# A change to a kernel

A Trainium2 kernel in raw Bass. Each change is traced through the code before it is run; then its result is given, and at the end why.

## The inputs

From the reference program:

~~~python
D_MODEL = 1024
BATCH = 1
SEQ = 256
DEPTH = 2
N_A_LAYERS = DEPTH // 2
N_B_LAYERS = DEPTH - N_A_LAYERS
MIX_W = D_MODEL
MEM_LEN = 256
MEM_HEADS = 4
MEM_HEAD_DIM = 64
MEM_W = MEM_HEADS * MEM_HEAD_DIM
SEQ_MIX_W = MIX_W - MEM_W
HGRN_EXPAND = 128
HGRN_HEADS = SEQ_MIX_W // HGRN_EXPAND
HGRN_DK = HGRN_EXPAND
HGRN_DV = SEQ_MIX_W // HGRN_HEADS
HGRN_CHUNK = 64
SB_HEAD_DIM = 64
SB_HEADS = SEQ_MIX_W // SB_HEAD_DIM
SB_BLOCK = 128
A_IN_W = 4 * SEQ_MIX_W + MEM_W
B_IN_W = SEQ_MIX_W + MEM_W
N_GROUPS = 4
EXPERTS_PER_GROUP = 4
N_EXPERTS = N_GROUPS * EXPERTS_PER_GROUP
TOP_K_IN_GROUP = 2
D_EXPERT = 256
DEEPNORM_ALPHA = (2 * DEPTH) ** 0.25
DEEPNORM_BETA = (8 * DEPTH) ** -0.25
LN_EPS = 1e-5
RMS_EPS = 1e-6
DEPTH_2 = 1
N_MIXERS = 2
N_ATTN_LAYERS = (DEPTH_2 + N_MIXERS - 1) // N_MIXERS
N_SSM_LAYERS = DEPTH_2 // N_MIXERS
ATTN_HEAD_DIM = 64
ATTN_HEADS = D_MODEL // ATTN_HEAD_DIM
Q_BLOCK = 128
SSM_EXPAND = 2
SSM_D_INNER = SSM_EXPAND * D_MODEL
SSM_HEAD_DIM = 64
def setup_inputs(seed=0):
    out = dict(first_inputs(seed))
    for name, value in second_inputs(seed + 1).items():
        if name != "x":
            out[name + "_2"] = value
    return out
def setup_inputs(seed=0):
    import zlib
    import numpy as np
    out = dict(_drawn_inputs(seed))
    spreads = {}
    factors = {'mem': 3.185,
     'a_gnorm': 8.0,
     'w_mem_kv': 3.141,
     'b_group': 8.0,
     'b_router': 8.0,
     'ln_mix_b_2': 2.844,
     'ffn_conv_b_2': 8.0,
     'ln_ffn_b_2': 2.956,
     'ple_b_gate_2': 24.108}
    for name, (base, spread) in spreads.items():
        noise = np.random.default_rng([zlib.crc32(name.encode()), seed]).standard_normal(out[name].shape)
        drawn = base * np.exp(spread * noise) if base else spread * noise
        out[name] = __import__('jax').numpy.asarray(drawn.astype(out[name].dtype))
    for name, factor in factors.items():
        out[name] = (out[name] * factor).astype(out[name].dtype)
    return out
~~~

## The kernel

This version passes the check below. Parts that the changes do not touch are left out, as marked.

~~~python
import math
from contextlib import ExitStack
import concourse.bass as bass
from concourse import mybir
F32 = mybir.dt.float32
F32R = mybir.dt.float32r
I32 = mybir.dt.int32
I8 = mybir.dt.int8
ALU = mybir.AluOpType
ACT = mybir.ActivationFunctionType
AX = mybir.AxisListType.X
P = 128
D = 1024
T = 256
TB = T // P
KC = D // P
SEQ_W = 768
# ... lines 18 to 36 left out
HALF = 2048
RING = 4
# ... lines 39 to 45 left out
AT = {}
_at = 0
for _name, _k in _sizes:
    AT[_name] = _at
    _at += _k
HALVES = _at
SLABS = 3 * RING
# ... lines 53 to 62 left out
GU_AT = [STREAM.index(("G", 2 * _p, 0)) for _p in range(PAIRS)]
DN_AT = [STREAM.index(("D", 2 * _p, 0)) for _p in range(PAIRS)]
def fills(h):
    return h // RING + 1 + (len(STREAM) // SLABS) * sum(h >= AT[e] for e in ("E0", "E1"))
def kept_at(layer, s):
    base = AT[f"E{layer}"]
    if s < RING:
        return "raw", (base + s) % RING
    j, part = divmod(s - RING, 2)
    return ("hi", "lo")[part], (base + j) % RING
def landed_at(layer, n):
    turn, s = divmod(n, SLABS)
    if s >= RING:
        return 32 * (len(STREAM) // SLABS * layer + turn + 1)
    base, slot = AT[f"E{layer}"], (AT[f"E{layer}"] + s) % RING
    return 32 * (sum(h % RING == slot for h in range(base)) + len(STREAM) // SLABS * layer + turn + 1)
def both(n):
    return n - n % 2 + 2
def slab_freed(part, h):
    for layer in range(2):
        j = h - AT[f"E{layer}"]
        if 0 <= j < RING:
            s = {"raw": j, "hi": RING + 2 * j, "lo": RING + 2 * j + 1}[part]
            return len(STREAM) * layer + both(len(STREAM) - SLABS + s)
    return None
GATE_TILES = [(0, 0, 512), (0, 512, 512), (1, 0, 512), (1, 512, 256), (1, 768, 256)]
GATE_BANK = [0, 1, 2, 3, 5]
LAST_WIDTH = GATE_TILES[-1][2]
NATIVE = [AT["B_V"], AT["B_V"] + 1, AT["C_V"], AT["C_V"] + 1]
SETS = {"x": 0, "mem": 2, "O0": 4, "L1": 6, "L3": 10, "p": 14, "L4": 15, "L5": 19}
O_ROWS = {1: ((0, 1, 6, 7), (2, 3, 4, 5)), 2: ((0, 1, 2, 3), (4, 5, 6, 7))}
UNITS = {}
_order = []
def _unit(name, h, n, banks, who):
    UNITS[name] = (h, n, banks, who)
    _order.append(name)
for _j in range(3):
    _unit(f"A_Q{_j}", AT["A_Q"] + _j, 1, [_j], "a")
for _j in range(3):
    _unit(f"A_F{_j}", AT["A_F"] + _j, 1, [(3 + _j) % 4], "v")
for _j, _w in enumerate("aaa"):
# ... lines 104 to 111 left out
_unit("B_V0", AT["B_V"], 2, [0, 2], "av")
_unit("B_V1", AT["B_V"] + 2, 1, [1], "v")
for _j, _name in enumerate(("B_K0", "B_Q0", "B_QM", "B_K1", "B_Q1", "B_K2", "B_Q2")):
# ... lines 115 to 117 left out
for _j in range(2):
    _unit(f"C_V{_j}", AT["C_V"] + 2 * _j, 2, [_j, 2 + _j], "av")
# ... lines 120 to 124 left out
def drained_by(name, who):
    upto = _order[:_order.index(name) + 1]
    return sum(who in UNITS[u][3] for u in upto)
def free_waits(name):
    i = _order.index(name)
    last = {}
# ... lines 131 to 134 left out
class Tally:
    def __init__(self, eng, sem):
        self.eng, self.sem, self.n, self.dyn = eng, sem, 0, None
# ... lines 138 to 141 left out
    def settle(self, but=0):
        n = self.n - but
        self.eng.wait_ge(self.sem, n if self.dyn is None else self.dyn + n)
# ... lines 145 to 152 left out
def build(nc, a, out, FAST_LIMIT=SLOTS):
    ctx = ExitStack()
    with ctx:
# ... lines 156 to 159 left out
        def over(name, of, shape, dt=F32, at=0):
            return nc.alloc_sbuf_tensor_at(name, shape, dt, offset=starts[of] + 4 * at)
        sems = {}
        def sem(name):
            if name not in sems:
                sems[name] = ctx.enter_context(nc.semaphore(name))
            return sems[name]
        raw = sb("raw", [P, RING, HALF])
        w_hi = sb("w_hi", [P, RING, HALF], F32R)
        w_lo = sb("w_lo", [P, RING, HALF], F32R)
        x_res = sb("x_res", [P, TB, D])
        xt = sb("xt", [P, 2, KC, T], F32R)
        xt_hi, xt_lo = xt[:, 0, :, :], xt[:, 1, :, :]
# ... lines 173 to 187 left out
        before = sb("before", [P, P])
# ... lines 189 to 198 left out
        ln_fm = sb("ln_fm", [P, 2, 2, KC])
# ... lines 200 to 202 left out
        f_w = sb("f_w", [P, KC, 2, 16], F32R)
# ... lines 204 to 218 left out
        hi_as_raw = over("hi_as_raw", "w_hi", [P, RING, HALF])
        lo_as_raw = over("lo_as_raw", "w_lo", [P, RING, HALF])
        x_slots = [over("x_slots0", "mt_hi", [P, KC, T]), over("x_slots1", "mt_lo", [P, KC, T])]
        ht = over("ht", "ht_hi", [P, 2, 2, T])
        y_parts = [[over(f"y_{part}{i}", of, [P, 2, 512], F32R, at) for part, at in (("hi", a0), ("lo", a0 + 1024))]
                   for i, (of, a0) in enumerate((("arena", 2048), ("arena", 4096), ("mixed", 0), ("xt", 0), ("xt", 2048)))]
        psum = ctx.enter_context(nc.psum_tensor("psum", [P, 8, 512], F32))
        def ar(at, *dims):
            n = 1
            for d in dims:
                n *= d
            v = arena[:, at:at + n]
            if len(dims) == 2:
                v = v.rearrange("p (a b) -> p a b", a=dims[0])
            elif len(dims) == 3:
                v = v.rearrange("p (a b c) -> p a b c", a=dims[0], b=dims[1])
            return v
# ... lines 236 to 241 stand in the diff
        x_hi, x_lo = (t[:].rearrange("p (b k) t -> p b (k t)", b=TB) for t in (xt_hi, xt_lo))
        xt_raw = ar(0, KC, T)
        bias_sb, bias_fox = ar(1536, P), ar(1664, P)
        logits_t = ar(8192, T)
        pl_bias = ar(7680, D)
        p_in_t = ar(8704, TB, 256)
        pp = [mem_k[:].rearrange("p l c t -> p (l c t)"), mem_v[:].rearrange("p l m c -> p (l m c)")]
        raw_in = [sem(f"raw_in{i}") for i in range(RING)]
# ... lines 250 to 253 left out
        hi_split = sem("hi_split")
        lo_split = sem("lo_split")
        half_used = sem("half_used")
        drained_a, drained_v = sem("drained_a"), sem("drained_v")
        tr_done, tr_hi, tr_lo = sem("tr_done"), sem("tr_hi"), sem("tr_lo")
# ... lines 259 to 261 left out
        def w_half(h, part):
            return part[:, h % RING, :]
        slab_in = [sem(f"slab_in{i}") for i in range(SLABS - RING)]
        slab_used = sem("slab_used")
        def slab(layer, n):
            part, slot = kept_at(layer, n % SLABS)
            return {"raw": raw, "hi": hi_as_raw, "lo": lo_as_raw}[part][:, slot, :]
        def slab_sem(layer, n):
            part, slot = kept_at(layer, n % SLABS)
            return raw_in[slot] if part == "raw" else slab_in[n % SLABS - RING]
# ... lines 272 to 277 left out
        def _(sp):
            def send(slot, dst_src):
                for dst, src in dst_src:
                    sp.dma_start(dst, src).then_inc(raw_in[slot], 16)
            def fm(w, col):
                v = w.rearrange("(k p) n -> p k n", p=P)[:, :, col:col + 256]
                return lambda r: [(r.rearrange("p (k n) -> p k n", k=8)[:, 4 * i:4 * i + 4, :],
                                   v[:, 4 * i:4 * i + 4, :]) for i in range(2)]
# ... lines 286 to 289 left out
            def tm_rows(w, col, ks):
                v = w.rearrange("(k p) n -> p k n", p=P)[:, :, col:col + 512]
                return lambda r: [(r.rearrange("p (k n) -> p k n", k=4)[:, 2 * i:2 * i + 2, :],
                                   v[:, ks[2 * i]:ks[2 * i] + 2, :]) for i in range(2)]
            def rows(w, chunk):
                v = w.rearrange("(k p) n -> p k n", p=P)[:, chunk:chunk + 2, :]
                return lambda r: [(r.rearrange("p (k n) -> p k n", k=2)[:, i, :], v[:, i, :]) for i in range(2)]
            h = 0
            def put(make):
                nonlocal h
                if h >= RING:
# ... lines 301 to 306 stand in the diff
                h += 1
            def experts(layer):
                base = AT[f"E{layer}"]
                assert h == base
                gate_up = a["gate_up"][layer]
                wd = a["w_down"][layer].rearrange("e (k p) n -> e p k n", p=P)
                for n, (kind, e, half) in enumerate(STREAM):
                    s = n % SLABS
                    if layer == 0 and n == SLABS - 2:
                        sp.wait_ge(sem("counted"), 2)
                    if n >= SLABS:
                        sp.wait_ge(slab_used, len(STREAM) * layer + both(n - SLABS))
                    elif s < RING:
                        sp.wait_ge(lo_split, base - RING + s + 1)
                    else:
                        sp.wait_ge(half_used, base - RING + (s - RING) // 2 + 1)
                    r, landed = slab(layer, n), slab_sem(layer, n)
                    if kind == "G":
                        for i in range(2):
                            cs = slice(HALF // 2 * i, HALF // 2 * i + HALF // 2)
                            sp.dma_start(r[:, cs], gate_up[e, half, :, cs]).then_inc(landed, 16)
                    else:
                        v = r.rearrange("p (k n) -> p k n", k=2)
                        for i in range(2):
                            sp.dma_start(v[:, i, :], wd[e, :, i, :]).then_inc(landed, 16)
            def gains(g, b, n):
                if n:
                    sp.wait_ge(ln_done, 4 * n)
# ... lines 335 to 342 stand in the diff
                    .then_inc(sem(f"x_in{c}"), 16)
                sp.dma_start(*first[c]).then_inc(raw_in[0] if c else sem("first_in"), 16)
# ... lines 345 to 354 stand in the diff
            put(fm(wa, 4 * SEQ_W))
            for half in range(2):
                put(fm(a["w_mem_kv"][0], MEM_W * half))
            put(fm(a["w_mem_kv"][1], MEM_W))
            for layer in range(2):
                if layer:
                    for half in range(2):
                        put(tm(a["w_kv_shared"], SEQ_W, half))
                    put(fm(a["w_kv_shared"], SEQ_W + 512))
                    for j in range(3):
                        put(fm(a["w_kv_shared"], 256 * j))
                        put(fm(a["b_w_in"][0], 256 * j))
                        if j == 0:
                            put(fm(a["b_w_in"][0], SEQ_W))
                    for half in range(2):
                        for j in range(2):
                            put(tm_rows(a["w_o"][1], 512 * j, O_ROWS[1][half]))
                else:
                    for half in range(2):
                        for j in range(2):
                            put(tm(a["w_o"][0], 512 * j, half))
                    put(fm(a["w_mem_kv"][1], 0))
                    sp.wait_ge(sem("mixed_ready"), 4)
                gains(a["ln_mix_g"][layer], a["ln_mix_b"][layer], 2 * layer)
                experts(layer)
            sp.dma_start(p_in_t, a["p_2"][0, 0].rearrange("(b p) d -> p b d", p=P)).then_inc(p_in, 16)
            wc = a["attn_w_in_2"][0]
            for j in range(2):
                for half in range(2):
                    put(tm(wc, 2 * D + 512 * j, half))
            for j in range(4):
                put(fm(wc, 256 * j))
                put(fm(wc, D + 256 * j))
            for half in range(2):
                for j in range(2):
                    put(tm(a["attn_w_out_2"][0], 512 * j, half))
            put(rows(a["ple_w_proj_2"][0], 0))
            gains(a["ln_mix_g_2"][0], a["ln_mix_b_2"][0], 4)
            sp.wait_ge(sem("logits"), 1)
# ... lines 394 to 407 left out
            for n, (b, at, width) in enumerate(GATE_TILES):
                sp.wait_ge(sem("result"), n + 1)
                cs = slice(at, at + width)
                sp.dma_start(out_v[:, b, cs], x_res[:, b, cs]).then_inc(out_in, 16)
            sp.wait_ge(out_in, 16 * len(GATE_TILES))
# ... lines 413 to 424 left out
        def _(pool):
# ... lines 426 to 455 left out
            pool.nop().then_inc(consts, 1)
# ... lines 457 to 469 left out
            pool.nop().then_inc(consts, 1)
# ... lines 471 to 480 left out
            pool.nop().then_inc(sem("r_sums_in"), 1)
# ... lines 482 to 561 left out
        def small_parts(part):
            return [(f_w[:, :, part, :], small_w[:, 2, 0:128].rearrange("p (k e) -> p k e", k=KC))]
        @block.tensor
        def _(pe):
            def mm(o, l, r, start, stop, skip=False):
                return pe.matmul(o, l, r, start=start, stop=stop, skip_group_check=skip)
# ... lines 568 to 574 left out
            def nothing(share):
                pass
            def fm_half(name, xh, xl, s=None, after=nothing):
                h, _, banks, _ = UNITS[name]
                free(name)
                if h:
                    pe.wait_ge(lo_split, h + 1)
# ... lines 582 to 595 stand in the diff
                                  n == 2 * KC - 1 and i == 2, skip=True)
# ... lines 597 to 602 stand in the diff
                    tm256_block(name, b, xh, xl, after)
            def tm256_block(name, b, xh, xl, after=nothing, ks=range(KC)):
                h, _, banks, _ = UNITS[name]
                pe.wait_ge(lo_split, h + 1)
                wh, wl = (w_half(h, w).rearrange("p (k n) -> p k n", k=8) for w in (w_hi, w_lo))
                for k in ks:
                    ts = slice(P * b, P * b + P)
                    for i, (x, w) in enumerate(passes(xh[:, k, ts], xl[:, k, ts], wh[:, k, :], wl[:, k, :])):
                        last = mm(psum[:, banks[0], 256 * b:256 * b + 256], x, w,
                                  b == 0 and k == 0 and i == 0, b == 1 and k == KC - 1 and i == 2, skip=True)
                    if (b, k) == (1, KC - 1):
                        last.then_inc(half_used, 1)
                    after((KC * b + k + 1) / (2 * KC))
            def tm_half(h, half, banks, xh, xl, after=nothing):
                pe.wait_ge(lo_split, h + 1)
                wh, wl = (w_half(h, w).rearrange("p (k n) -> p k n", k=4) for w in (w_hi, w_lo))
                for b in range(TB):
                    for kk in range(4):
                        k = 4 * half + kk
                        ts = slice(P * b, P * b + P)
                        for i, (x, w) in enumerate(passes(xh[:, k, ts], xl[:, k, ts], wh[:, kk, :], wl[:, kk, :])):
                            last = mm(psum[:, banks[b], :], x, w, k == 0 and i == 0, k == KC - 1 and i == 2)
                        if (b, kk) == (1, 3):
                            last.then_inc(half_used, 1)
                        after((4 * b + kk + 1) / 8)
            def tm_block(h, half, b, bank, xh, xl, fresh=True):
                pe.wait_ge(lo_split, h + 1)
                wh, wl = (w_half(h, w).rearrange("p (k n) -> p k n", k=4) for w in (w_hi, w_lo))
                ts = slice(P * b, P * b + P)
                for kk in range(4):
                    k = 4 * half + kk
                    for i, (x, w) in enumerate(passes(xh[:, k, ts], xl[:, k, ts], wh[:, kk, :], wl[:, kk, :])):
                        last = mm(psum[:, bank, :], x, w, fresh and k == 0 and i == 0, k == KC - 1 and i == 2,
                                  skip=True)
                if b:
                    last.then_inc(half_used, 1)
# ... lines 639 to 641 left out
            def mark(banks):
                for bank in banks:
                    mm(psum[:, bank, :], zeros_r[:], zeros_r[:].rearrange("p (o n) -> p o n", o=1)
                       .to_broadcast([P, 4, P]), True, True, skip=True).then_inc(sem("marked"), 1)
            def turn(s, src, chunk0, n=4):
                if s >= 2:
                    pe.wait_ge(tr_lo, s - 1)
                bank = 4 + 2 * (s % 2)
                for c in range(n):
                    for b in range(TB):
                        k = chunk0 + c
                        last = pe.transpose(psum[:, bank + c // 2, T * (c % 2) + P * b:T * (c % 2) + P * b + P],
                                            src[:, b, P * k:P * k + P], ident[:])
                last.then_inc(tr_done, 1)
            def turn_block(s, n, b):
                pe.wait_ge(tr_lo, s)
                for k in range(KC):
                    if k % 4 == 0:
                        pe.wait_ge(ln_done, 4 * n + 2 * b + k // 4 + 1)
                    last = pe.transpose(turned(b)[:, k // 4, k % 4, :], x_res[:, b, P * k:P * k + P], ident[:])
                    if k % 4 == 3:
                        last.then_inc(tr_done, 1)
            def turn_part(s, n, b, c):
                pe.wait_ge(tr_lo, s)
                pe.wait_ge(ln_done, 4 * n + 2 * b + c + 1)
                for k in range(4 * c, 4 * c + 4):
                    last = pe.transpose(turned(b)[:, c, k % 4, :], x_res[:, b, P * k:P * k + P], ident[:])
# ... lines 669 to 675 stand in the diff
                              half == 1 and kk == 3, skip=True)
                    if kk == 3:
                        last.then_inc(sem("native_used"), 1)
                    after(kk)
            def keep_busy(n, bank):
                for _ in range(n):
                    mm(psum[:, bank, :], zeros_r[:], zeros_r[:].rearrange("p (o n) -> p o n", o=1)
                       .to_broadcast([P, 4, P]), True, True)
            def split_ready(s):
                pe.wait_ge(tr_lo, s + 1)
            def turn_p():
# ... lines 687 to 690 left out
                                            p_in_t[:, b, P * c:P * c + P], ident[:])
                last.then_inc(tr_done, 1)
            pe.wait_ge(consts, 1)
            keep_busy(9, 4)
            pe.wait_ge(consts, 2)
            pe.wait_ge(sem("x_in0"), 16)
# ... lines 697 to 706 stand in the diff
            for j in range(3):
                fm_half(f"A_F{j}", xt_hi, xt_lo)
            pe.wait_ge(tr_lo, 4)
            def a_step(st):
                p, i = divmod(st, STEPS)
                if i <= len(LEVELS):
                    pe.wait_ge(sem("x_ready"), decayed(st))
                else:
                    pe.wait_ge(drained_a, drained_by(f"A_Q{p}", "a"))
# ... lines 716 to 733 left out
            for n, h in enumerate(A_HALVES):
# ... lines 735 to 798 left out
            def project(s):
                base = AT["O0"]
# ... lines 801 to 818 left out
            def project_chunks(layer, ks, b, js=(0, 1)):
                at, chunks = (0, B_CHUNK) if layer == 1 else (8, list(range(KC)))
                order = O_ROWS[layer][0] + O_ROWS[layer][1]
                for j in js:
                    for k in ks:
# ... lines 824 to 826 left out
                        pe.wait_ge(lo_split, h + 1)
                        pe.wait_ge(sem("unit_taken"), at + chunks.index(k) + 1)
# ... lines 829 to 834 left out
                        if b and kk == 3:
                            last.then_inc(half_used, 1)
# ... lines 837 to 869 left out
            def experts(layer):
                s = {n: sem(f"{n}{layer}") for n in MOE_SEMS}
                base = AT[f"E{layer}"]
# ... lines 873 to 941 left out
                def part(p, c, b):
# ... lines 943 to 947 left out
                def close_sums():
                    for c in range(2):
                        part(PAIRS - 2, c, 0)
                    for c in range(2):
                        part(PAIRS - 1, c, 0).then_inc(sem("moe_done"), 1)
# ... lines 953 to 958 left out
                    for c in range(2):
                        part(PAIRS - 3, c, 1).then_inc(sem("moe_done"), 1)
# ... lines 961 to 1009 left out
                def hooks(p):
                    g = p // 2
                    def after(k):
                        if k != 2:
                            return
                        if p == 0 and layer == 0:
                            pe.wait_ge(drained_a, drained_by("MK1", "a"))
                        if p == 1:
                            pe.wait_ge(s["perm_out"], 1)
                        if p % 2 == 0:
                            gates_of(g)
                        turn_perm(p)
                        if p == 1:
                            pe.wait_ge(h_ready, pair_of(layer, 1))
                        if p < 2:
                            gather_two(p)
                        else:
                            scatter(p - 2, range(TB) if p - 2 < PAIRS - HELD else range(1))
                        if p:
                            pe.wait_ge(s["gates_out"], g + 1)
                            pe.wait_ge(s["perm_out"], p + 1)
                            turn_h(p - 1)
                        if p > 1 and g < GROUPS - 1:
                            gather_two(p)
# ... lines 1034 to 1160 left out
            def middle(u):
# ... lines 1162 to 1167 left out
                for hh in range(2):
                    o, sp = psum[:, slot(u) + hh, :], b_s[:, p % 2, hh, :]
# ... lines 1170 to 1238 left out
            def fox_scores(p):
# ... lines 1240 to 1250 left out
                for hh in range(2):
                    h = 2 * p + hh
                    mm(o[hh][:, 0:384], c_pick[:, h:h + 1].to_broadcast([P, P]), c_rows,
                       False, False, skip=True)
# ... lines 1255 to 1285 left out
            def row_block(h, b, xh, xl, bank, first, last_one, after=nothing):
                pe.wait_ge(lo_split, h + 1)
# ... lines 1288 to 1299 left out
                if b:
                    last.then_inc(half_used, 1)
# ... lines 1302 to 1322 left out
            def up_pair(j, h, i=None):
                for q in range(2):
                    pe.wait_ge(lo_split, h + q + 1 if i is None else i * 4 + (h + q + 1))
# ... lines 1326 to 1333 left out
                    last.then_inc(half_used, 1)
# ... lines 1335 to 1347 left out
            def gate_tile(n, after=nothing):
# ... lines 1349 to 1351 left out
                for k in range(KC):
                    h = AT["PG"] + 2 * (at // 512) + k // 4
                    if k % 4 == 0:
                        split_ready(SETS["L5"] + 2 * b + k // 4)
                        pe.wait_ge(lo_split, h + 1)
                    ws = slice(at % 512, at % 512 + width)
                    wh, wl = (w_half(h, w).rearrange("p (k n) -> p k n", k=4)[:, k % 4, ws] for w in (w_hi, w_lo))
                    for i, (x, w) in enumerate(passes(xt_hi[:, k, ts], xt_lo[:, k, ts], wh, wl)):
                        last = mm(o, x, w, k == 0 and i == 0 and n < len(GATE_TILES) - 1, k == KC - 1 and i == 2,
                                  skip=True)
# ... lines 1362 to 1377 left out
        def _(act):
            own = Tally(act, sem("act_own"))
            done = [0]
            def fn(o, i, f, **kw):
                return act.activation(o, i, f, **kw)
            limit = [AT["E0"]]
            def round_to(upto):
                while done[0] < min(upto, limit[0]):
                    h = done[0]
                    act.wait_ge(raw_in[h % RING], 32 * fills(h))
                    if h >= RING:
                        act.wait_ge(half_used, h - RING + 1)
                    if slab_freed("hi", h):
                        act.wait_ge(slab_used, slab_freed("hi", h))
                    fn(w_half(h, w_hi), w_half(h, raw), ACT.Copy).then_inc(hi_split, 1)
                    done[0] += 1
            def used(h):
                round_to(h + 1 + AHEAD)
                act.wait_ge(half_used, h + 1)
            def split_set(s):
                act.wait_ge(tr_done, s + 1)
                dst, c0 = (mt_hi, 4 * (s - 2)) if s in (2, 3) else (xt_hi, 4 * (s % 2))
                fn(dst[:, c0:c0 + 4, :].rearrange("p k t -> p (k t)"),
                   psum[:, 4 + 2 * (s % 2):6 + 2 * (s % 2), :].rearrange("p b n -> p (b n)"), ACT.Copy)\
                    .then_inc(tr_hi, 1)
            def split_block(s, b):
                for c in range(2):
                    act.wait_ge(tr_done, s + 2 * b + c + 1)
                    fn(of_block(xt_hi, b)[:, c, :, :], turned(b)[:, c, :, :], ACT.Copy).then_inc(tr_hi, 1)
            def copy_unit(name, dst, bank, scale=1.0, f=ACT.Copy):
                used(UNITS[name][0] + UNITS[name][1] - 1)
                fn(dst, psum[:, bank, 0:dst.free_size()], f, scale=scale).then_inc(drained_a, 1)
            def set_sum(b, j, alpha):
# ... lines 1411 to 1422 stand in the diff
            act.dma_start(r_bias[:], a["r_bias"].rearrange("(o l) e -> o l e", o=1).to_broadcast([P, 2, 20]))\
                .then_inc(small_in, 16)
            act.dma_start(f_bias[:], a["attn_b_f_2"].to_broadcast([P, 16])).then_inc(small_in, 16)
            act.dma_start(conv[:], a["conv"]).then_inc(small_in, 16)
            act.dma_start(ln_fm[:], a["ln_fm"]).then_inc(small_in, 16)
            act.dma_start(gain[:, 0, 0:SEQ_W], a["a_gnorm"].to_broadcast([P, SEQ_W])).then_inc(gnorm_in, 16)
            round_to(3)
            def pair(v, p):
                return v[:, 2 * p:2 * p + 2, :].rearrange("p h t -> p (h t)")
            for j in range(3):
                copy_unit(f"A_Q{j}", pair(hq, j), UNITS[f"A_Q{j}"][2][0], f=ACT.Silu)
            act.preload_act_table_set("natural_log_exp_and_others")
            split_set(2)
            split_set(3)
            act.wait_ge(small_in, 96)
            for v, w in small_parts(0):
                last = fn(v, w, ACT.Copy)
# ... lines 1440 to 1519 left out
            def experts(layer):
                base = AT[f"E{layer}"]
# ... lines 1522 to 1532 left out
                def round_x(b):
                    act.wait_ge(ln_done, 8 * layer + 2 * b + 2)
                    act.wait_ge(half_used, AT[f"O{layer}"] + 4)
                    fn(x_hi[:, b, :], x_res[:, b, :], ACT.Copy).then_inc(sem("x_rounded"), 1)
# ... lines 1537 to 1565 left out
                def round_y(p, cs=range(2)):
                    for c in cs:
# ... lines 1568 to 1571 left out
                        fn(y_of(p)[0][:, c, :], psum[:, Y_BANK[c], :], ACT.Copy).then_inc(s["y_hi"], 1)
# ... lines 1573 to 1588 left out
                def dense_path():
# ... lines 1590 to 1594 left out
                    for p in range(PAIRS):
# ... lines 1596 to 1605 left out
                        for e in range(2):
                            last = fn(ht[:, e, :, :], psum[:, 4 + e, :].rearrange("p (f t) -> p f t", f=2), ACT.Copy)
                        last.then_inc(ht_ready, 1)
                    round_to(base + 2)
                for r, bank in enumerate(FIRST_BANKS):
# ... lines 1611 to 1615 left out
                for b in range(TB):
                    fn(psum[:, 2 * b:2 * b + 2, :], x_res[:, b, :].rearrange("p (c n) -> p c n", c=2), ACT.Copy)
                limit[0] = (AT["E1"], HALVES)[layer]
                with act.If(load > FAST_LIMIT):
                    dense_path()
                    done[0] = base
                with act.Else():
                    short_path()
            act.wait_ge(half_used, AT["MV1"] + 1)
            fn(mem_v[:, 1, :, :].rearrange("p m c -> p (m c)"), psum[:, 3, :], ACT.Copy).then_inc(drained_a, 1)
            act.wait_ge(sem("mixed_ready"), 3)
            set_sum(1, 0, ALPHA)
            act.wait_ge(drained_a, drained_by("MV1", "a"))
            set_sum(1, 1, ALPHA)
            split_set(5)
            round_to(AT["O0"] + 6)
            experts(0)
            def split_first(s, base):
                for c in range(2):
# ... lines 1635 to 1641 stand in the diff
                split_other(s)
                round_to(base + 4)
            def split_other(s):
                for c in range(2):
                    act.wait_ge(tr_done, s + 2 + c + 1)
                    fn(of_block(xt_hi, 1)[:, c, :, :], turned(1)[:, c, :, :], ACT.Copy).then_inc(tr_hi, 1)
            split_first(SETS["L1"], AT["B_V"])
            copy_unit("B_V0", mixed[:, 0, 0:512], 0)
            round_to(AT["B_KQ"] + 5)
            def first(u):
# ... lines 1652 to 1673 left out
            def out_high(at, u, chunk):
                act.wait_ge(sem("unit_out"), at + u + 1)
                fn(mt_hi[:, chunk, :], psum[:, slot(u), 0:T], ACT.Copy).then_inc(sem("unit_hi"), 1)
# ... lines 1677 to 1705 left out
            act.wait_ge(tr_done, SETS["p"] + 1)
            fn(ht_hi[:, 0, :, :].rearrange("p k t -> p (k t)"), psum[:, 7, :], ACT.Copy).then_inc(tr_hi, 1)
            act.wait_ge(sem("c_turned"), 1)
            fn(c_rows[:, 0:P], psum[:, 6, 0:P], ACT.Copy)
            fn(c_rows[:, P:384], psum[:, 6, 0:T], ACT.Copy).then_inc(sem("c_split"), 1)
# ... lines 1711 to 1722 left out
            def fox_pt(p):
# ... lines 1724 to 1726 left out
                fn(c_pt[:, p % 2, :, :], psum[:, slot(p):slot(p) + 2, 0:384], ACT.Copy).then_inc(sem("fox_pt"), 1)
# ... lines 1728 to 1759 left out
            act.wait_ge(half_used, AT["PP"] + 1)
            pp_copy(1)
            def ff_pair(j, i=None):
# ... lines 1763 to 1767 left out
                else:
                    hh = h + 3
                    act.wait_ge(raw_in[hh % RING], at(32 * fills(hh), 32))
                    act.wait_ge(half_used, at(hh - RING + 1, 4))
                    fn(w_half(hh, w_hi), w_half(hh, raw), ACT.Copy).then_inc(hi_split, 1)
                    act.wait_ge(half_used, at(h + 1, 4))
# ... lines 1774 to 1787 left out
                else:
                    hh = h + 4
                    act.wait_ge(raw_in[hh % RING], at(32 * fills(hh), 32))
                    act.wait_ge(half_used, at(hh - RING + 1, 4))
                    fn(w_half(hh, w_hi), w_half(hh, raw), ACT.Copy).then_inc(hi_split, 1)
                act.wait_ge(sem("ff_conv"), at(j + 1, 2))
                fn(ff_g[:, j % 2, :], ff_t[:, j % 2, :], ACT.Gelu).then_inc(sem("ff_gelu"), 1)
                act.wait_ge(half_used, at(h + 2, 4))
# ... lines 1796 to 1802 left out
            def row_round(j):
                if j >= 4:
                    act.wait_ge(half_used, AT["DN"] + j - 3)
                q = 2 * (j % 4)
                fn(mt_hi[:, q:q + 2, :].rearrange("p k t -> p (k t)"), ff_a[:, 2 * j:2 * j + 2, :]
                   .rearrange("p k t -> p (k t)"), ACT.Copy).then_inc(sem("fa_hi"), 1)
# ... lines 1809 to 1833 left out
        def _(dve):
            own = Tally(dve, sem("dve_own"))
            done = [0]
            def split_half(h, up):
                dve.wait_ge(hi_split, up)
                return dve.tensor_tensor(w_half(h, w_lo), w_half(h, raw), w_half(h, w_hi).bitcast(F32),
                                         ALU.subtract).then_inc(lo_split, 1)
            limit = [AT["E0"]]
            def split_to(upto):
                while done[0] < min(upto, limit[0]):
                    h = done[0]
                    if h >= RING:
                        dve.wait_ge(half_used, h - RING + 1)
# ... lines 1847 to 1850 left out
            def used(h, ahead=AHEAD):
                split_to(h + 1 + ahead)
                dve.wait_ge(half_used, h + 1)
            def rest(o, whole, hi):
                return dve.tensor_tensor(o, whole, hi.bitcast(F32), ALU.subtract)
            def split_set(s):
                dve.wait_ge(tr_hi, s + 1)
                if s in (2, 3):
                    hi, lo, c0 = mt_hi, mt_lo, 4 * (s - 2)
                else:
                    hi, lo, c0 = xt_hi, xt_lo, 4 * (s % 2)
                flat = "p k t -> p (k t)"
                rest(lo[:, c0:c0 + 4, :].rearrange(flat),
                     psum[:, 4 + 2 * (s % 2):6 + 2 * (s % 2), :].rearrange("p b n -> p (b n)"),
                     hi[:, c0:c0 + 4, :].rearrange(flat)).then_inc(tr_lo, 1)
            def split_block(s, b):
                for c in range(2):
                    dve.wait_ge(tr_hi, s + 2 * b + c + 1)
                    rest(of_block(xt_lo, b)[:, c, :, :], turned(b)[:, c, :, :], of_block(xt_hi, b)[:, c, :, :])\
                        .then_inc(tr_lo, 1)
            def copy_unit(name, dst, bank, scale=None, ahead=AHEAD):
                used(UNITS[name][0] + UNITS[name][1] - 1, ahead)
                src = psum[:, bank, 0:dst.free_size()]
                if scale is None:
                    ins = dve.tensor_copy(dst, src)
                else:
                    ins = dve.tensor_scalar(dst, src, scale, None, ALU.mult)
                ins.then_inc(drained_v, 1)
            def pair(v, p):
                return v[:, 2 * p:2 * p + 2, :].rearrange("p h t -> p (h t)")
            dve.wait_ge(consts, 3)
# ... lines 1882 to 1893 stand in the diff
                .then_inc(sem("both_ready"), 1)
            own.link(dve.tensor_tensor(c_pick[:], ident[:, 0:16], ident[:, 32:48], ALU.add))
            dve.tensor_scalar(c_pick[:], c_pick[:].bitcast(F32), -1.0, None, ALU.mult)\
                .then_inc(sem("pick_ready"), 1)
            split_to(AT["A_F"] + 3)
            split_set(2)
            split_set(3)
            dve.wait_ge(small_h, 1)
            for (lo, whole), (hi, _) in zip(small_parts(1), small_parts(0)):
                last = rest(lo, whole, hi)
            last.then_inc(small_l, 1)
            def forget(j):
                if j:
                    dve.wait_ge(sem("g_ready"), j)
                dve.wait_ge(half_used, AT["A_F"] + j + 1)
# ... lines 1909 to 1947 left out
            def a_scale(st):
# ... lines 1949 to 1953 left out
                dve.wait_ge(drained_a, drained_by(f"A_Q{p}", "a"))
# ... lines 1955 to 1997 left out
            for n, h in enumerate(A_HALVES):
# ... lines 1999 to 2005 left out
                if 3 * n < N_STEPS <= 3 * n + 3:
                    dve.wait_ge(drained_a, drained_by("A_IG2", "a"))
                    dve.wait_ge(gnorm_in, 16)
                    dve.tensor_tensor(hg[:], hg[:], gain[:, 0, 0:SEQ_W].rearrange("p (o n) -> p o n", o=1)
                                      .to_broadcast([P, TB, SEQ_W]), ALU.mult).then_inc(sem("gate_ready"), 1)
# ... lines 2011 to 2062 left out
            def norm(n, eps, ready, then, between=0, upto=0, scaled=0):
                first = 3 + 2 * n
# ... lines 2065 to 2074 left out
                def shift(b):
                    dve.wait_ge(rstd_ready, first + b + 1)
# ... lines 2077 to 2100 left out
            def expert_norm(n, ready, s, base):
                first = 3 + 2 * n
                for b in range(TB):
# ... lines 2104 to 2115 left out
                    dve.wait_ge(rstd_ready, first + b + 1)
# ... lines 2117 to 2122 left out
                for c in range(2):
                    dve.wait_ge(tr_hi, s + 2 + c + 1)
                    rest(of_block(xt_lo, 1)[:, c, :, :], turned(1)[:, c, :, :], of_block(xt_hi, 1)[:, c, :, :])\
                        .then_inc(tr_lo, 1)
                split_to(base + 2)
                for c in range(2):
                    rest(of_block(xt_lo, 0)[:, c, :, :], x_plain[:, 4 * c:4 * c + 4, :], of_block(xt_hi, 0)[:, c, :, :])\
                        .then_inc(tr_lo, 1)
            def projected(layer):
                def ready(b, c=0):
# ... lines 2133 to 2136 left out
                    else:
                        dve.wait_ge(half_used, h + 4)
# ... lines 2139 to 2148 left out
            def mix_norm(layer):
                n, ready = 2 * layer, projected(layer)
                sum_seen = sem("sum_seen")
                def measure(b):
                    for c in range(2):
                        dve.bn_stats(stats[:, b, c, :], psum[:, 2 * b + c, :]).then_inc(sum_seen, 1)
                    dve.nop().then_inc(drained_v, 1)
# ... lines 2156 to 2177 left out
                def rest_x(b):
                    dve.wait_ge(sem("x_rounded"), 2 * layer + b + 1)
                    rest(x_lo[:, b, :], x_res[:, b, :], x_hi[:, b, :]).then_inc(sem("x_rest"), 1)
# ... lines 2181 to 2206 left out
            def choose(layer):
# ... lines 2208 to 2219 left out
                dve.nop().then_inc(sem("chosen"), 1)
# ... lines 2221 to 2231 left out
            def weigh(layer):
# ... lines 2233 to 2243 left out
                dve.nop().then_inc(sem("gated"), 1)
            def experts(layer):
                base = AT[f"E{layer}"]
# ... lines 2247 to 2331 left out
            def out_low(at, u, chunk):
                dve.wait_ge(sem("unit_hi"), at + u + 1)
                rest(mt_lo[:, chunk, :], psum[:, slot(u), 0:T], mt_hi[:, chunk, :]).then_inc(sem("unit_taken"), 1)
# ... lines 2335 to 2378 left out
            rest(c_rows[32:48, P:384], psum[32:48, 6, 0:T], c_rows[32:48, P:384]).then_inc(sem("c_split"), 1)
            dve.wait_ge(tr_hi, SETS["p"] + 1)
            rest(ht_lo[:, 0, :, :].rearrange("p k t -> p (k t)"), psum[:, 7, :],
                 ht_hi[:, 0, :, :].rearrange("p k t -> p (k t)")).then_inc(tr_lo, 1)
# ... lines 2383 to 2415 left out
            dve.nop().then_inc(sem("ff_free"), 2)
            norm(4, LN_EPS, projected(2), then=SETS["L4"])
            split_to(AT["UP"] + 3)
            def ff_pair(j, i=None):
# ... lines 2420 to 2427 left out
                else:
                    hh = h + 3
                    dve.wait_ge(half_used, at(hh - RING + 1, 4))
# ... lines 2431 to 2446 left out
                if i is None:
                    split_to(h + 2 + AHEAD)
                    dve.wait_ge(half_used, h + 2)
                else:
                    hh = h + 4
                    dve.wait_ge(half_used, at(hh - RING + 1, 4))
                    split_half(hh, at(hh + 1, 4))
                    dve.wait_ge(half_used, at(h + 2, 4))
# ... lines 2455 to 2483 left out
            def downed(b, c):
                if b == 0:
                    dve.wait_ge(sem("down_b0"), 1)
                else:
                    dve.wait_ge(half_used, AT["DN"] + FC // 2)
            norm(5, LN_EPS, downed, then=SETS["L5"], between=AT["PG"] + 3, scaled=HALVES)
            dve.wait_ge(sem("pl_bias_in"), 16)
            def gate_sum(n):
                b, at, width = GATE_TILES[n]
                cs = slice(at % 512, at % 512 + width)
# ... lines 2494 to 2496 left out
            def gate_out(n):
                b, at, width = GATE_TILES[n]
                cs = slice(at, at + width)
# ... lines 2500 to 2502 left out
                dve.tensor_tensor(x_res[:, b, cs], x_res[:, b, cs], s, ALU.add).then_inc(sem("result"), 1)
# ... lines 2504 to 2508 left out
_FULL = ["x", "mem", "a_w_in", "a_gnorm", "b_w_in", "w_kv_shared", "w_mem_kv", "w_o", "ln_mix_g", "ln_mix_b",
# ... lines 2510 to 2512 left out
def kernel(**inputs):
    import numpy as np
    import concourse.bacc as bacc
    from concourse import mybir as mb
    from concourse.bass_utils import run_bass_kernel_spmd
    arrays = {n: np.ascontiguousarray(inputs[n]) for n in _FULL}
# ... lines 2519 to 2524 stand in the diff
    router = [np.concatenate([np.asarray(inputs["w_group"][l]), np.asarray(inputs["w_router"][l])], axis=1)
              for l in range(2)]
    arrays["r_weights"] = np.ascontiguousarray(np.stack([by_row(r) for r in router], axis=1))
    mix = np.stack([np.asarray(inputs["ln_mix_g"]), np.asarray(inputs["ln_mix_b"])], axis=1)
    arrays["ln_fm"] = np.ascontiguousarray(mix.reshape(2, 2, 8, 128).transpose(3, 0, 1, 2))
    arrays["r_bias"] = np.concatenate([np.asarray(inputs["b_group"]), np.asarray(inputs["b_router"])], axis=1)
    arrays["f_weights"] = by_row(np.asarray(inputs["attn_w_in_2"])[0][:, 3 * 1024:])
    taps = np.concatenate([np.asarray(inputs["ffn_conv_w_2"])[0], np.asarray(inputs["ffn_conv_b_2"])], axis=0)
    arrays["conv"] = np.ascontiguousarray(taps.reshape(4, 22, 128).transpose(2, 0, 1))
    nc = bacc.Bacc("TRN2", target_bir_lowering=False, num_devices=1, dynamic_dma_scratch_size=1024)
    a, named = {}, {}
    for name, v in arrays.items():
        named[f"in_{name}"] = v
        a[name] = nc.dram_tensor(f"in_{name}", v.shape, mb.dt.from_np(v.dtype), kind="ExternalInput").ap()
    out = nc.dram_tensor("out_0", (1, 256, 1024), mb.dt.from_np(np.dtype("float32")), kind="ExternalOutput").ap()
# ... lines 2540 to 2542 left out
~~~

## The check

Each version is built for the chip and then run in the instruction-level simulator with its race detector on. The run must end, and the outputs must be finite and agree with the reference within bounds. A version can fail by a data race, a semaphore race, a deadlock, NaN or inf, wrong values, a read of memory that it has not written, or a refusal by the build. The simulator fills memory that was never written with NaN and refuses most reads of bytes that still belong to an earlier tile. The race detector takes semaphore waits and drains, with what follows from them, as order. Queue order serves between TensorE's matmuls and transposes, except in the row-tile case below; on another engine it does not order a compute instruction's write after an earlier compute instruction's read, whatever the distance. It also counts as data races, when nothing orders them, two engines on one PSUM bank and 32-partition quadrant, reads included; two matmuls from different row tiles of one tiling mode into one bank and quadrant; and two Pool instructions in which different Q7 cores both read or both write the same 16 partitions, the cores being counted from each operand's start partition. A wait on an engine's compute instruction covers its earlier compute instructions. Most reads of SBUF or PSUM bytes last written under another tensor's name are refused, padding included.

## Change 1, to the kernel above

~~~diff
--- before.py
+++ after.py
@@ -236,6 +236,7 @@
         def y_of(p):
             return y_parts[p % 3 if p < PAIRS - 2 else p - PAIRS + 5]
         x_plain = ar(0, KC, P)
+        xf_plain = ar(3072, KC, T)
         small_w = ar(7680, 3, 160)
         r_beta = ar(8192, 2, KC, 20)
         r_part = ar(8512, 2, 4, 20)
@@ -301,6 +302,8 @@
                     sp.wait_ge(lo_split, h - RING + 1)
                 if slab_freed("raw", h):
                     sp.wait_ge(slab_used, slab_freed("raw", h))
+                if h == RING:
+                    sp.wait_ge(half_used, 1)
                 if h - RING in NATIVE:
                     sp.wait_ge(sem("native_used"), NATIVE.index(h - RING) + 1)
                 send(h % RING, make(raw[:, h % RING, :]))
@@ -335,8 +338,11 @@
                 for i, v in enumerate((g, b)):
                     sp.dma_start(gain[:, i, :], v.rearrange("(o d) -> o d", o=1).to_broadcast([P, D]))\
                         .then_inc(gain_in, 16)
+            def laid(w):
+                return lambda r: [(r[:, HALF // 2 * i:HALF // 2 * i + HALF // 2], w[:, HALF // 2 * i:HALF // 2 * i + HALF // 2])
+                                  for i in range(2)]
             wa = a["a_w_in"][0]
-            first = fm(wa, 0)(raw[:, 0, :])
+            first = laid(a["a_first"][0])(raw[:, 0, :])
             for c in range(2):
                 cs = slice(512 * c, 512 * c + 512)
                 sp.dma_start(x_res[:, :, cs], a["x"][0].rearrange("(b p) d -> p b d", p=P)[:, :, cs])\
@@ -345,10 +351,10 @@
             sp.nop().then_inc(raw_in[0], 16)
             h = 1
             for j in range(1, 3):
-                put(fm(wa, 256 * j))
+                put(laid(a["a_first"][j]))
             sp.dma_start(mixed[:], a["mem"][0].rearrange("(b p) d -> p b d", p=P)).then_inc(mem_in, 16)
             for j in range(3):
-                put(fm(wa, SEQ_W + 256 * j))
+                put(laid(a["a_first"][3 + j]))
             for j in range(3):
                 for half in range(2):
                     put(tm(wa, 2 * SEQ_W + 512 * j, half))
@@ -582,14 +588,7 @@
                 fm_products(h, banks[0], xh, xl, s, after)
             def fm_products(h, bank, xh, xl, s=None, after=nothing):
                 wh, wl = (w_half(h, w).rearrange("p (k n) -> p k n", k=8) for w in (w_hi, w_lo))
-                order = [(c, k) for c in range(2) for k in range(KC)]
-                if s is not None:
-                    order.sort(key=lambda v: v[1] // 4)
-                for n, (c, k) in enumerate(order):
-                    if s is not None and c == 0 and k % 4 == 0:
-                        if h == 0:
-                            pe.wait_ge(*((sem("first_lo"), 1) if k == 0 else (lo_split, 1)))
-                        split_ready(s + k // 4)
+                for n, (c, k) in enumerate([(c, k) for c in range(2) for k in range(KC)]):
                     ws = slice(P * c, P * c + P)
                     for i, (x, w) in enumerate(passes(xh[:, k, :], xl[:, k, :], wh[:, k, ws], wl[:, k, ws])):
                         last = mm(psum[:, bank, T * c:T * c + T], w, x, n == 0 and i == 0,
@@ -597,6 +596,18 @@
                     if n == 2 * KC - 1:
                         last.then_inc(half_used, 1)
                     after((n + 1) / (2 * KC))
+            def fm_native(bank, after):
+                w = raw[:, 0, :].rearrange("p (k n) -> p k n", k=8)
+                for part in range(2):
+                    pe.wait_ge(raw_in[0] if part else sem("first_in"), 32 if part else 16)
+                    pe.wait_ge(sem("plain_in"), part + 1)
+                    for n in range(KC):
+                        c, k = n // 4, 4 * part + n % 4
+                        last = mm(psum[:, bank, T * c:T * c + T], w[:, k, P * c:P * c + P], xf_plain[:, k, :],
+                                  part == 0 and n == 0, part == 1 and n == KC - 1, skip=True)
+                        if part == 1 and n == KC - 1:
+                            last.then_inc(half_used, 1)
+                        after(part, n)
             def tm256(name, xh, xl, after=nothing):
                 free(name)
                 for b in range(TB):
@@ -669,7 +680,7 @@
                 last.then_inc(tr_done, 1)
             def native_block(h, half, bank, after=nothing):
                 pe.wait_ge(raw_in[h % RING], 32 * fills(h))
-                pe.wait_ge(sem("plain_in"), NATIVE.index(h) + 1)
+                pe.wait_ge(sem("plain_in"), NATIVE.index(h) + 3)
                 w = raw[:, h % RING, :].rearrange("p (k n) -> p k n", k=4)
                 for kk in range(4):
                     last = mm(psum[:, bank, :], x_plain[:, 4 * half + kk, :], w[:, kk, :], half == 0 and kk == 0,
@@ -697,10 +708,14 @@
             turn(0, x_res, 0)
             keep_busy(3, 0)
             pe.wait_ge(consts, 3)
-            pe.wait_ge(sem("x_in1"), 16)
-            turn(1, x_res, 4)
-            for j in range(3):
-                fm_half(f"A_Q{j}", xt_hi, xt_lo, 0)
+            def turn_rest(part, n):
+                if part == 0 and n == 2:
+                    pe.wait_ge(sem("x_in1"), 16)
+                    turn(1, x_res, 4)
+            fm_native(0, turn_rest)
+            split_ready(1)
+            for j in range(1, 3):
+                fm_half(f"A_Q{j}", xt_hi, xt_lo)
             pe.wait_ge(mem_in, 16)
             turn(2, mixed, 0)
             turn(3, mixed, 4)
@@ -1411,12 +1426,16 @@
                 fn(psum[:, 2 * b + j, :], x_res[:, b, 512 * j:512 * j + 512], ACT.Copy, scale=alpha)\
                     .then_inc(sem("sums_set"), 1)
             act.preload_act_table_set("silu_and_others")
-            split_set(0)
-            act.wait_ge(sem("first_in"), 16)
-            fn(w_hi[:, 0, 0:HALF // 2], raw[:, 0, 0:HALF // 2], ACT.Copy).then_inc(sem("first_hi"), 1)
-            split_set(1)
-            act.wait_ge(raw_in[0], 32)
-            fn(w_hi[:, 0, HALF // 2:], raw[:, 0, HALF // 2:], ACT.Copy).then_inc(hi_split, 1)
+            flat = "p k t -> p (k t)"
+            for part in range(2):
+                ks = slice(4 * part, 4 * part + 4)
+                act.wait_ge(tr_done, part + 1)
+                fn(xf_plain[:, ks, :].rearrange(flat),
+                   psum[:, 4 + 2 * part:6 + 2 * part, :].rearrange("p b n -> p (b n)"), ACT.Copy)\
+                    .then_inc(sem("plain_in"), 1)
+                act.wait_ge(sem("plain_in"), part + 1)
+                fn(xt_hi[:, ks, :].rearrange(flat), xf_plain[:, ks, :].rearrange(flat), ACT.Copy).then_inc(tr_hi, 1)
+            act.nop().then_inc(hi_split, 1)
             done[0] = 1
             act.dma_start(small_w[:, 0:2, :], a["r_weights"]).then_inc(small_in, 16)
             act.dma_start(small_w[:, 2, 0:128], a["f_weights"]).then_inc(small_in, 16)
@@ -1635,7 +1654,7 @@
                     act.wait_ge(tr_done, s + c + 1)
                     fn(x_plain[:, 4 * c:4 * c + 4, :], turned(0)[:, c, :, :], ACT.Copy).then_inc(sem("plain_in"), 1)
                 for c in range(2):
-                    act.wait_ge(sem("plain_in"), NATIVE.index(base) + c + 1)
+                    act.wait_ge(sem("plain_in"), NATIVE.index(base) + c + 3)
                     fn(of_block(xt_hi, 0)[:, c, :, :], x_plain[:, 4 * c:4 * c + 4, :], ACT.Copy).then_inc(tr_hi, 1)
                 act.preload_act_table_set("natural_log_exp_and_others")
                 round_to(base + 3)
@@ -1882,12 +1901,13 @@
             dve.tensor_copy(ident_r[:], ident[:])
             dve.tensor_copy(bias_sb_r[:], bias_sb[:])
             dve.tensor_copy(bias_fox_r[:], bias_fox[:]).then_inc(consts_r, 1)
-            split_set(0)
-            dve.wait_ge(sem("first_hi"), 1)
-            rest(w_lo[:, 0, 0:HALF // 2], raw[:, 0, 0:HALF // 2], w_hi[:, 0, 0:HALF // 2]).then_inc(sem("first_lo"), 1)
-            split_set(1)
-            dve.wait_ge(hi_split, 1)
-            rest(w_lo[:, 0, HALF // 2:], raw[:, 0, HALF // 2:], w_hi[:, 0, HALF // 2:]).then_inc(lo_split, 1)
+            flat = "p k t -> p (k t)"
+            for part in range(2):
+                ks = slice(4 * part, 4 * part + 4)
+                dve.wait_ge(tr_hi, part + 1)
+                rest(xt_lo[:, ks, :].rearrange(flat), xf_plain[:, ks, :].rearrange(flat),
+                     xt_hi[:, ks, :].rearrange(flat)).then_inc(tr_lo, 1)
+            dve.nop().then_inc(lo_split, 1)
             done[0] = 1
             split_to(3)
             dve.tensor_tensor(f_both[0:32, :], ident[0:32, 0:16], ident[0:32, 16:32], ALU.add)\
@@ -2519,6 +2539,8 @@
     def by_row(w):
         n = w.shape[-1]
         return np.ascontiguousarray(np.asarray(w).reshape(8, 128, n).transpose(1, 0, 2).reshape(128, 8 * n))
+    first = np.asarray(inputs["a_w_in"])[0][:, 0:1536].reshape(8, 128, 6, 256).transpose(2, 1, 0, 3)
+    arrays["a_first"] = np.ascontiguousarray(first).reshape(6, 128, 2048)
     both = np.stack([np.asarray(inputs["w_gate"]), np.asarray(inputs["w_up"])], axis=3)
     both = both.reshape(2, 16, 2, 4, 128, 512).transpose(0, 1, 2, 4, 3, 5)
     arrays["gate_up"] = np.ascontiguousarray(both).reshape(2, 16, 2, 128, 2048)
~~~

### Trace

1. Hunks in order.
 - `xf_plain = ar(3072, KC, T)`: new view of arena words 3072 to 5119.
 - `put`: extra SP wait `half_used` 1 at h = 4.
 - `laid`, `first`, and the A_Q and A_F puts: DMA sources become `a_first`.
 - `fm_products`: the `s` branch and its waits are removed.
 - `fm_native`: new; bank 0, `raw` slot 0, `first_in`, `raw_in[0]`, `plain_in`, `half_used`.
 - `native_block` and `split_first`: `plain_in` counts +2.
 - PE start: `turn(1)` moves inside `fm_native(0, turn_rest)`, then `split_ready(1)`.
 - ACT start: PSUM to `xf_plain`, then to `xt_hi`, then a nop on `hi_split`.
 - DVE start: `xt_lo` from `xf_plain`, then a nop on `lo_split`.
 - Host: `a_first` of shape (6,128,2048).

2. Layout of the new input. Columns 0:1536 are reshaped to (8,128,6,256) and transposed by (2,1,0,3), giving [chunk, p, k, 256]. Entry [j][p, 256k+n] is w[128k+p, 256j+n]. `fm(wa, 256*j)` put the same value at slot column 256k+n. Chunks 3 to 5 begin at column 768 = SEQ_W, which matches A_F. `laid` cuts at 1024, so its first piece holds k = 0..3. Destination and source are both [128,1024]. The weights arrive unchanged.

3. Does `fm_native` wait for each piece? Part 0 waits `first_in` 16 and reads k = 0..3, which is piece 0. Part 1 waits `raw_in[0]` 32. The contributors are 16 from the second DMA and 16 from `sp.nop().then_inc(raw_in[0], 16)`, so 32 needs both. Could the refill at h = 4 contribute? Its put waits `half_used` 1, which comes from the last matmul of part 1, after that wait. Neither early data nor a foreign increment can meet it.

4. Slot 0 reuse. Formerly `lo_split` 1 implied that `raw` had been read. Now it comes from `dve.nop()` and implies nothing about PE. h = 3 goes to slot 3, and h = 4 is the first refill of slot 0. `if h == RING: sp.wait_ge(half_used, 1)` orders it after every PE read. ACT and DVE no longer read raw slot 0 for h = 0. For h = 4, `w_hi` slot 0 is written after `half_used` 1 and nobody read it for h = 0. Covered.

5. Accumulation in bank 0. Part 0: n = 0 gives c = 0, k = 0 with start; n = 4 gives c = 1, k = 0 without start. The Trainium skill's PSUM page says that `first_mm` clears the bits of the whole 2 KiB bank in the written quadrants, so n = 4 overwrites its columns 256:512, left by `keep_busy(3, 0)`. n = 7 is c = 1, k = 3. Part 1 adds k = 4..7 to both halves and stops at n = 7. Each half gets eight products, once each. After n = 2 of part 0, `turn(1)` writes banks 6 and 7, whose bits are separate from bank 0. Both matmul operands are fp32 in SBUF, K = 128, M = 128, N = 256, output 1 KiB in one bank: legal.

6. Can the start deadlock? PE does `turn(0)`, so `tr_done` 1; ACT copies banks 4 and 5, `plain_in` 1; PE runs n = 0..2, waits `x_in1`, turns set 1, `tr_done` 2; ACT raises `plain_in` 2; PE runs part 1 and raises `half_used` 1. SP issues x, both pieces, h = 1, 2, mem and h = 3 before it blocks at h = 4. PE's chain needs only earlier SP DMAs and the Pool constants. No cycle.

7. ACT and DVE data. ACT writes `xf_plain`, waits its own `plain_in` part+1, and reads it: that same-engine read is ordered. The `xt_hi` copy raises `tr_hi` 1, then 2; DVE waits the same number, which covers both ACT instructions, and subtracts `xt_hi` from `xf_plain` into `xt_lo`, raising `tr_lo`. PE then takes `split_ready(1)`, that is `tr_lo` 2, before A_Q1. Banks 4 and 5 are overwritten by `turn(2)` after `tr_lo` 1, and 6 and 7 by `turn(3)` after `tr_lo` 2; each follows the ACT read. DVE no longer touches those banks.

8. The nops. `hi_split` receives 1 from `act.nop()` and then one per rounded half, so `hi_split` 2 needs h = 1's copy. `lo_split` 2 likewise needs `split_half(1)`. The PSUM page warns that a nop's increment is not a completion signal. Who uses value 1? `fm_half` waits only `h + 1` for h > 0, the old `hi_split` 1 wait is gone, and SP at h = 4 also has `half_used` 1. No data rests on the nops.

9. Counts of `plain_in`. Two are raised at the start. `split_first` then raises 3 and 4 for B_V, 5 and 6 for C_V. `native_block` waits index + 3 = 3, 4, 5, 6, and the ACT copies wait index + c + 3, the same numbers. The printed waits on this semaphore agree. `half_used` still gets one increment for h = 0, so the later thresholds hold. `copy_unit("A_Q0")` waits 1 before draining bank 0.

10. The removed `s` handling. A caller that still passed `s` would lose `split_ready`. The printed callers are A_Q, now without `s` behind an explicit wait, and A_F without one; other calls stand in lines left out. `free("A_Q0")` is also skipped; it is the first unit in `_order`, so no earlier unit holds bank 0.

11. Arena words 3072 to 5119. Printed views: `x_plain` 0 to 1023, `xt_raw` 0 to 2047, bias staging 1536 to 1791, `small_w`, `r_beta`, `r_part`, `logits_t`, `pl_bias` and `p_in_t` from 7680 up, and y parts from 2048 and 4096, used in the experts much later. Early ones miss the range. A gap remains: `half_used` 1 does not cover DVE's second read of `xf_plain`, so ACT's first drain into `hq` would race if `hq` lay there. The placement of `hq` is left out. Any writer behind `half_used` 2 follows PE's `tr_lo` 2 wait and so all readers.

12. Weighing. Every printed producer and consumer pair closes. The riskiest new access is the fp32 read of raw slot 0 by PE against the refill, closed by `if h == RING: sp.wait_ge(half_used, 1)`. What remains is a hidden arena neighbour or a hidden `s` caller, either of which could be a data race. The forecast is a pass.

Verdict before the run: it passes the check (chance of passing: 77 in 100).

### Result

The version passed the check.

## Why change 1 passed

A near version failed with a data race:

~~~text
RaceCondition: Single-core race (core 0)
WRITE(raw) without proper synchronization with prior op READ(raw) which is PE instruction #32, but this WRITE is only synchronized with PE instructions through #31. The current op is SDMA packets on HWDGE queue of SP (qSPDynamicHW) engines 0,1,2,3,4,5,6,7,8,9,10,11,12,13,14,15 (#11 on engine 0).
Prior Instruction I-832 :  PE Matmult out=[dt.float32@psum_set:[[4096, 128], [1, 256]]] in=[dt.float32@arena_set+3840:[[9216, 128], [1, 256]], dt.float32@raw_set+768:[[8192, 128], [1, 128]]] start_tensor_calc=False stop_tensor_calc=False tile_size=(128, 128) tile_position=(0, 0) 
[cut]
~~~

From that version to this one:

~~~diff
--- before.py
+++ after.py
@@ -89,5 +89,5 @@
 GATE_BANK = [0, 1, 2, 3, 5]
 LAST_WIDTH = GATE_TILES[-1][2]
-NATIVE = [0, AT["B_V"], AT["B_V"] + 1, AT["C_V"], AT["C_V"] + 1]
+NATIVE = [AT["B_V"], AT["B_V"] + 1, AT["C_V"], AT["C_V"] + 1]
 SETS = {"x": 0, "mem": 2, "O0": 4, "L1": 6, "L3": 10, "p": 14, "L4": 15, "L5": 19}
 O_ROWS = {1: ((0, 1, 6, 7), (2, 3, 4, 5)), 2: ((0, 1, 2, 3), (4, 5, 6, 7))}
@@ -303,4 +303,6 @@
                 if slab_freed("raw", h):
                     sp.wait_ge(slab_used, slab_freed("raw", h))
+                if h == RING:
+                    sp.wait_ge(half_used, 1)
                 if h - RING in NATIVE:
                     sp.wait_ge(sem("native_used"), NATIVE.index(h - RING) + 1)
@@ -607,5 +609,4 @@
                             last.then_inc(half_used, 1)
                         after(part, n)
-                pe.nop().then_inc(sem("native_used"), 1)
             def tm256(name, xh, xl, after=nothing):
                 free(name)
@@ -680,5 +681,5 @@
             def native_block(h, half, bank, after=nothing):
                 pe.wait_ge(raw_in[h % RING], 32 * fills(h))
-                pe.wait_ge(sem("plain_in"), NATIVE.index(h) + 2)
+                pe.wait_ge(sem("plain_in"), NATIVE.index(h) + 3)
                 w = raw[:, h % RING, :].rearrange("p (k n) -> p k n", k=4)
                 for kk in range(4):
@@ -1654,5 +1655,5 @@
                     fn(x_plain[:, 4 * c:4 * c + 4, :], turned(0)[:, c, :, :], ACT.Copy).then_inc(sem("plain_in"), 1)
                 for c in range(2):
-                    act.wait_ge(sem("plain_in"), NATIVE.index(base) + c + 2)
+                    act.wait_ge(sem("plain_in"), NATIVE.index(base) + c + 3)
                     fn(of_block(xt_hi, 0)[:, c, :, :], x_plain[:, 4 * c:4 * c + 4, :], ACT.Copy).then_inc(tr_hi, 1)
                 act.preload_act_table_set("natural_log_exp_and_others")
~~~

The change could most easily have broken at the refill of `raw` slot 0, which PE now reads directly as fp32. The only older guard at h = 4 is `lo_split` 1, now raised by `dve.nop()` behind `tr_hi` 2, so it reaches back to `turn(1)` only. That transpose group runs after n = 2 of part 0. The five remaining matmuls of part 0 and all eight of part 1 come later. `if h == RING: sp.wait_ge(half_used, 1)` covers them, because that increment sits on the last matmul of part 1, and a wait on an engine's compute instruction covers its earlier compute instructions.

The near version had 0 in `NATIVE`, so the put waited `native_used` 1, raised by `pe.nop()`. The message names the pair: the refill of `raw` against the matmul reading `raw_set+768` and `arena_set+3840`, which is k = 3, c = 0, n = 3 of part 0. The order reached PE #31 only, likely the last transpose of `turn(1)`. The deciding rule is in the Trainium skill's PSUM page: a nop is sequencer-only, and its increment can fire while a matmul is in flight. The message applies it to a DMA overwriting SBUF. Damage on a chip was not run.

The trace in hindsight. The forecast was right. Step 4 decided it, with `half_used` 1 placed before the refill. One statement there is false: `lo_split` 1 "implies nothing about PE". Through `tr_hi` 2 and `tr_done` 2 it covers PE up to the end of `turn(1)`, matmuls n = 0..2 included, and leaves 13 uncovered; the message's "through #31" fits this. Step 8 cited the nop rule correctly. Step 9's C_V counts, step 10's unseen callers and step 11's place of `hq` rested on left-out lines. The pass settles those three doubts for the checker.

To carry over. When an engine begins to read a DMA buffer directly, check that the refill waits on an increment attached to that engine's last reading instruction or to a later compute instruction of that engine (a drain serves too), not merely on a nop behind it with no wait or drain between, or on an old consumer's semaphore that does not reach back to that read.
